# A change to a kernel

A Trainium2 kernel in Tile. Each change is traced through the code before it is run; then its result is given, and at the end why.

## The inputs

From the reference program:

~~~python
D_MODEL = 1024
BATCH = 1
SEQ = 256
DEPTH = 2
N_MIXERS = 2
EPS = 1e-6
LRU_WIDTH = 1280
LRU_BLOCKS = 10
LRU_BLOCK_W = LRU_WIDTH // LRU_BLOCKS
LRU_CONV = 4
LRU_C = 8.0
N_HEADS = 16
HEAD_DIM = 64
N_KV = 4
GROUP = N_HEADS // N_KV
N_BRANCH = 3
CMP_BLOCK = 32
CMP_STRIDE = 16
CMP_HIDDEN = 256
SEL_BLOCK = 64
N_SELECT = 8
WINDOW = 512
Q_BLOCK = 64
FORCED_BONUS = 1e4
NEG = -1e30
Q_COLS = N_HEADS * HEAD_DIM
KV_COLS = 2 * N_KV * HEAD_DIM
NSA_IN = Q_COLS + N_BRANCH * KV_COLS + N_BRANCH * N_HEADS
D_FF = 3072
FFN_CONV = 3
GRID_W = 64
CTX_LEN = 256
CONV_W = 512
CONV_K = 31
NA_HEADS = 8
NA_W = NA_HEADS * HEAD_DIM
NA_KH_MAX = 8
NA_KW = 16
NA_QCW = 16
NA_KCW = 32
NA_NCB = GRID_W // NA_QCW
GQA_Q_HEADS = 8
GQA_KV_HEADS = 2
GQA_Q_W = GQA_Q_HEADS * HEAD_DIM
GQA_KV_W = GQA_KV_HEADS * HEAD_DIM
Q_BLOCK_2 = 128
FFN_HIDDEN = ((8 * D_MODEL + 767) // 768) * 256
ROPE_THETA = 10000.0
NEG_2 = -1e30
IN_WIDTH = sum(IN_SPLITS)
_drawn_inputs = setup_inputs
def setup_inputs(seed=0):
    out = dict(first_inputs(seed))
    for name, value in second_inputs(seed + 1).items():
        if name != "x":
            out[name + "_2"] = value
    return out
def setup_inputs(seed=0):
    import zlib
    import numpy as np
    out = dict(_drawn_inputs(seed))
    spreads = {}
    factors = {'lru_gate_b': 3.116,
     'nsa_cmp_b1': 8.0,
     'ffn_conv_b': 3.666,
     'b_mod_2': 4.288,
     'norm1_g_2': 6.2,
     'norm2_g_2': 2.696,
     'conv_b_2': 8.0,
     'conv_ln_g_2': 6.082,
     'conv_ln_b_2': 8.0,
     'na_rpb_2': 8.0,
     'q_norm_g_2': 8.0,
     'k_norm_g_2': 8.0}
    for name, (base, spread) in spreads.items():
        noise = np.random.default_rng([zlib.crc32(name.encode()), seed]).standard_normal(out[name].shape)
        drawn = base * np.exp(spread * noise) if base else spread * noise
        out[name] = __import__('jax').numpy.asarray(drawn.astype(out[name].dtype))
    for name, factor in factors.items():
        out[name] = (out[name] * factor).astype(out[name].dtype)
    return out
~~~

## The kernel

This version passes the check below. Parts that the changes do not touch are left out, as marked.

~~~python
import numpy as np
import concourse.bass as bass
import concourse.tile as tile
from concourse import mybir
F32 = mybir.dt.float32
F32R = mybir.dt.float32r
AF = mybir.ActivationFunctionType
ALU = mybir.AluOpType
PSUM = bass.MemoryType.PSUM
EPS = 1e-6
NEG = -1e30
T = 256
# ... lines 13 to 34 left out
def constants():
# ... lines 36 to 50 left out
    qs = np.zeros((128, 8), np.float32)
    ho = head_order()
    for i in range(8):
        for hf in range(2):
# ... lines 55 to 65 left out
    tt = np.arange(256)
# ... lines 67 to 69 left out
        hf, w = dd // 32, dd % 32
# ... lines 71 to 94 left out
def pack(inp):
# ... lines 96 to 165 left out
    rp = np.concatenate([g["na_rpb_2"].reshape(2, 8, 465), np.full((2, 8, 1), NEG, f32)], axis=2)
    rp = rp[:, :, ix.reshape(2, 128, 256)]
    d["rpb"] = rp.reshape(2, 4, 2, 2, 128, 256).transpose(0, 1, 4, 3, 2, 5)
    for l in range(2):
        w = g["w_in_2"][l]
        a, nq_, nk_, nv, gq_, gk_, gv, gt = 0, 1024, 1536, 2048, 2560, 3072, 3200, 3328
        tiles = tcols(gk_, 1)
# ... lines 173 to 182 left out
              for h in range(2)]
        d[f"w_v{l}"] = np.stack([wide(w, c) for c in vt])
        gro = np.concatenate([np.arange(64 * h, 64 * h + 64) for j in range(4) for h in (j, 4 + j)])
        br = np.stack([g["w_conv_out_2"][l], g["w_na_out_2"][l], g["w_gqa_out_2"][l][gro]])
        d[f"w_br{l}"] = br.reshape(3, 4, 128, 4, 256).transpose(3, 0, 2, 1, 4).reshape(4, 3, 128, 1024)
        d[f"w_out{l}"] = out_pieces(g["w_out_2"][l], (4, 4))
        d[f"w_ffn_in{l}"] = mtiles(g["w_ffn_in_2"][l], [t for f in range(22) for t in (
            np.arange(128 * f, 128 * f + 128), np.arange(2816 + 128 * f, 2944 + 128 * f))])
        d[f"w_ffn_out{l}"] = out_pieces(g["w_ffn_out_2"][l], (4, 4, 4, 4, 2, 4))
    return d
def build(tc, A, out, stop=99):
    from contextlib import ExitStack
    nc = tc.nc
    act = nc.scalar.activation
    copy = nc.scalar.copy
    mm = nc.tensor.matmul
    tt = nc.vector.tensor_tensor
    stt = nc.vector.scalar_tensor_tensor
    ts = nc.vector.tensor_scalar
    AX = mybir.AxisListType.X
    def pool(name, bufs=1, side="left", **kw):
        return tc.tile_pool(name=name, bufs=bufs, side=side, reuse_waits="tile", **kw)
    with ExitStack() as es:
        cp = es.enter_context(pool("cp"))
        wp = es.enter_context(pool("wp"))
        sp = es.enter_context(pool("sp"))
# ... lines 209 to 211 left out
        nc.sync.dma_start(vec[:, 0:VEC["nsa_g"][0]], A["vec"][:, 0:VEC["nsa_g"][0]])
        for i in range(4):
            nc.sync.dma_start(x[:, 2 * i:2 * i + 2], A["xT"][:, 2 * i:2 * i + 2])
        def late_loads():
            nc.sync.dma_start(cst, A["cst"])
            nc.sync.dma_start(vec[:, VEC["nsa_g"][0]:NV], A["vec"][:, VEC["nsa_g"][0]:NV])
# ... lines 218 to 220 left out
        def C(name, a=0, b=None):
            o, n = CST[name]
            return cst[:, o + a:o + (n if b is None else b)]
        ident = C("ident")
        one2 = C("ones")
        epst = cp.tile([128, 1], F32, name="epst")
        nc.vector.memset(epst, EPS)
        mods = [[cp.tile([128, 48], F32, name=f"mod{l}{s}") for s in range(2)] for l in range(2)]
        extra, wturn = [], [0]
# ... lines 230 to 238 stand in the diff
            tt(l[:, :w], raw[:, :w], h[:, :w].bitcast(F32), op=ALU.subtract)
            return h[:, :w], l[:, :w]
        def mview(ch, k):
            return [c.rearrange("p (k c) -> p k c", k=k) for c in ch]
        def mtile(ap):
            return mview(wtile(ap), 8)
        def mm3(ps, w, xx, start, stop):
            mm(ps, w[0], xx[0], start=start, stop=False, skip_group_check=True)
            mm(ps, w[0], xx[1], start=False, stop=False, skip_group_check=True)
            return mm(ps, w[1], xx[0], start=False, stop=stop, skip_group_check=True)
        def mm3_halves(pss, ws, xs, first=True):
            for j, (a, b) in enumerate(((0, 0), (0, 1), (1, 0))):
                for hf in range(2):
                    r = slice(hf * 64, hf * 64 + 64)
                    mm(pss[hf], ws[a][r], xs[b][r], start=first and j == 0, stop=j == 2, skip_group_check=True)
        def proj(ps, ch, xs, n=slice(0, T), first=True):
            for k in range(8):
                last = mm3(ps, [c[:, k] for c in ch], [a[:, k, n] for a in xs], first and k == 0, k == 7)
# ... lines 257 to 261 left out
        def rsqrt_small(pl, src, n, scale, nm):
            r = pl.tile([128, n], F32, name=nm, bufs=2)
            v = pl.tile([128, n], F32, name=nm + "v", bufs=2)
            t = pl.tile([128, n], F32, name=nm + "t", bufs=2)
            act(r, src, AF.Sqrt, scale=scale, bias=epst)
            ts(v, src, scale, EPS, op0=ALU.mult, op1=ALU.add)
            nc.vector.reciprocal(r, r)
            tt(t, r, r, op=ALU.mult)
            tt(t, t, v, op=ALU.mult)
            ts(t, t, -0.5, 1.5, op0=ALU.mult, op1=ALU.add)
            tt(r, r, t, op=ALU.mult)
            return r
        def col_sums(ps, o, src, first, last, ncols=T):
            for t in range(ncols // 128):
                mm(ps[:, o + 2 * t:o + 2 * t + 2], src[:, 128 * t:128 * t + 128], one2, start=first and t == 0,
                   stop=last, skip_group_check=True)
        def spread(ps, r, c0, ntok, first=True):
            for t in range(ntok):
                last = mm(ps[:, 128 * t:128 * t + 128], r[:, c0 + 2 * t:c0 + 2 * t + 1].to_broadcast([128, 128]), ident,
                          start=first and t == 0, stop=True, skip_group_check=True)
# ... lines 282 to 288 stand in the diff
        def ac_ps(nm="ac"):
            return pmm.tile([128, 512], F32, name=nm, tag="ac", bufs=4)
        xgh = p1.tile([128, 8, T], F32R, name="xgh")
        xgl = p1.tile([128, 8, T], F32R, name="xgl")
        xs = (xgh, xgl)
        class Norm:
            def __init__(self, gname, gi):
                self.g, self.gi = gname, gi
                self.ps = mm_ps("nps")
            def pair(self, i):
                for k in (2 * i, 2 * i + 1):
                    g = V(self.g, self.gi + k)
                    act(xgh[:, k], x[:, k], AF.Identity, scale=g)
                    stt(xgl[:, k], x[:, k], g, xgh[:, k].bitcast(F32), op0=ALU.mult, op1=ALU.subtract)
# ... lines 303 to 306 left out
                sq = sp.tile([128, 2, T], F32, name="sq", bufs=2)
                act(sq, x[:, 2 * i:2 * i + 2], AF.Square)
                if i < 3:
                    nc.gpsimd.tensor_tensor(self.acc, self.acc, sq, op=ALU.add)
                else:
                    self.sq = sq
            def finish(self, inst):
                with tc.issue_after(inst.ins):
                    for k in range(2):
                        col_sums(self.ps, 0, self.acc[:, k], k == 0, False)
                        col_sums(self.ps, 0, self.sq[:, k], False, k == 1)
# ... lines 318 to 320 left out
                copy(self.rstd, self.ps[:, 256:512])
        def out_mm(acc, w, y, m, first, last):
            mm3(acc[m // 2][:, (m % 2) * T:(m % 2) * T + T], [c[:, m * 128:m * 128 + 128] for c in w], y,
                first and m % 2 == 0, last)
        def out_proj(acc, ws, ys, first, last, on_pair=None):
            if not last:
                for w, y, f in zip(ws, ys, (first, False)):
# ... lines 328 to 346 left out
        def modulation():
# ... lines 348 to 355 left out
            def steps(l):
                for g in range(3):
                    ps = pmm.tile([128, 512], F32, name="gm", tag="gm", bufs=1)
# ... lines 359 to 367 left out
                    pt = pmm.tile([128, 512], F32, name="gm", tag="gm", bufs=1)
# ... lines 369 to 378 left out
        with pool("lru") as lp:
            nm = Norm("lru_g", 0)
# ... lines 381 to 423 left out
                raw = wp.tile([128, 1024], F32, name="raw", tag="raw", bufs=3)
# ... lines 425 to 444 left out
            for j in range(5):
                ps = mm_ps()
                for i in range(2):
                    n = 2 * j + i
                    ch = w_x[0] if n == 0 else mtile(A["lru_in"][n])
# ... lines 450 to 463 left out
                for i in range(2):
                    n = 2 * j + i
                    pg = ac_ps("pg")
# ... lines 467 to 482 left out
            nm = None
            for j in range(5):
                s = slice(2 * j, 2 * j + 2)
                tt(yb[:, s], yb[:, s], xc[:, s], op=ALU.mult)
                hs = split2(yb[:, s])
                ws = [wtile(A["lru_out"][2 * j + kk]) for kk in range(2)]
                if j == 4:
                    nm = Norm("ffn_g", 0)
                out_proj(acc, ws, [[a[:, kk] for a in hs] for kk in range(2)], j == 0, j == 4, nm and nm.pair)
        gemv = modulation()
        with tc.high_priority(offset=-100000):
# ... lines 494 to 497 left out
        def conv_ffn(l, nm, next_norm):
            with pool(f"ffn{l}") as fp:
# ... lines 500 to 506 left out
                for j in range(13):
                    cur = None
                    if j < 12:
# ... lines 510 to 521 left out
                        for i in range(2):
                            f = 2 * j + i
                            act(cv[:, i], ap[:, i, 2:258], AF.Identity, scale=V("ffn_cw", 72 * l + 48 + f),
                                bias=V("ffn_cb", 24 * l + f))
# ... lines 526 to 535 left out
                        cur = (fh, fl)
                    if prev is not None:
                        ws = [wtile(A[f"ffn_out{l}"][2 * (j - 1) + kk]) for kk in range(2)]
                        if j == 12:
                            nxt = next_norm()
# ... lines 541 to 546 left out
        nm = conv_ffn(0, nm, lambda: Norm("nsa_g", 0))
        if stop == 2:
            return finish()
        with pool("nsa") as np_, ExitStack() as ph:
            px = ph.enter_context(pool("nsx"))
            hrtok = np_.tile([128, 4], F32, name="hrtok")
            w2 = np_.tile([128, 256], F32, name="w2")
# ... lines 554 to 574 left out
            for kv in range(2):
                ps = in_pair(2 * kv)
                st = px.tile([128, 2, T], F32, name="st", bufs=2)
# ... lines 578 to 586 left out
                for hf in range(2):
                    pp = pos[:, 8 * hf:8 * hf + 8].unsqueeze(2).unsqueeze(3).to_broadcast([128, 8, 4, 15])
                    tt(dst[:, 8 * hf:8 * hf + 8, :, 0:15], v[:, :, :, hf:hf + 15, 0], pp, op=ALU.add)
            ph_ps = ac_ps("ph")
            def compress_part(q):
                w1 = []
# ... lines 593 to 608 left out
            def values(br):
                pv = [mm_ps(f"pv{q}") for q in range(2)]
                for k0, nk in ((0, 3), (3, 3), (6, 2)):
                    ch = mview(wtile(A["nsa_v"][br, :, 280 * k0:280 * (k0 + nk)], 280 * nk), nk)
# ... lines 613 to 623 left out
            qh = np_.tile([128, 8, T], F32R, name="qh")
            ql = np_.tile([128, 8, T], F32R, name="ql")
# ... lines 626 to 646 left out
            pt = ac_ps("pt")
# ... lines 648 to 679 left out
            def cmp_attention(p):
                hs = slice(8 * p, 8 * p + 8)
# ... lines 682 to 707 left out
            qs = (qh, ql)
            def attention(i):
# ... lines 710 to 714 left out
                for br in range(2):
                    ss = [mm_ps("s") for _ in range(2)]
# ... lines 717 to 731 left out
                for hf in range(2):
                    for br in range(2):
                        act(p0[:, hf, br], p0[:, hf, br], AF.Exp, bias=mx[:, hf, 0, br:br + 1],
                            accum_out=ls[:, hf, 0, br:br + 1])
                        act(p1_[:, hf, br], p1_[:, hf, br], AF.Exp, bias=mx[:, hf, 1, br:br + 1],
                            accum_out=ls[:, hf, 1, br:br + 1])
# ... lines 738 to 755 left out
                po = ac_ps("po")
# ... lines 757 to 770 left out
            for i in range(8):
# ... lines 772 to 776 left out
                if i == 3:
                    ws = [wtile(A["nsa_out"][k]) for k in range(4)]
                    for m in range(4):
                        po = pmm.tile([128, 512], F32, name="gm", tag="gm", bufs=1)
# ... lines 781 to 785 left out
            for j in (2, 3):
                ws = [wtile(A["nsa_out"][2 * j + kk]) for kk in range(2)]
                if j == 3:
                    nm = Norm("ffn_g", 8)
# ... lines 790 to 795 left out
        hs = (hh, hl)
# ... lines 797 to 806 left out
        def behind(inst):
            return ExitStack() if inst is None else tc.issue_after(inst.ins)
        class Stats:
# ... lines 810 to 812 left out
            def tile(self, k):
                if k == 0:
                    act(self.acc, self.src[:, 0], AF.Square)
                    return
                sq = sp.tile([128, 2, T], F32, name="sq", bufs=2)[:, 0]
                act(sq, self.src[:, k], AF.Square)
                (nc.gpsimd if k < 7 else nc.vector).tensor_tensor(self.acc, self.acc, sq, op=ALU.add)
                if k == 1:
                    act(sp.tile([128, 1], F32, name="pre"), self.src[:, 0, 0:1], AF.Sqrt, scale=0.0, bias=epst)
# ... lines 822 to 828 left out
        class FinalNorm:
            def __init__(self):
                self.ps = mm_ps("fps")
            def pair(self, i):
                for k in (2 * i, 2 * i + 1):
# ... lines 834 to 836 left out
                    sq = sp.tile([128, 2, T], F32, name="sq", bufs=2) if k else self.acc
# ... lines 838 to 842 left out
            def finish(self, inst):
# ... lines 844 to 855 left out
                self.gm = sp.tile([128, 8], F32, name="gm8")
# ... lines 857 to 860 left out
        for _ in gemv:
            pass
        with pool("cx0", side="right") as c0:
            cx = c0.tile([128, 8, T], F32, name="cx0")
            nc.sync.dma_start(cx, A["ctxT"])
            st = Stats(cx)
            for k in range(8):
                st.tile(k)
# ... lines 869 to 873 left out
        def mm_ps(nm="mm"):
            turn[0] += 1
            if turn[0] % 4 == 0:
                return pmm.tile([128, 512], F32, name=nm, tag="gm", bufs=1)
            return pmm.tile([128, 512], F32, name=nm, tag="mm", bufs=3)
# ... lines 879 to 884 left out
        def out_group(aps, ys, l, gate, streams, N, after=None):
            nk = len(ys)
# ... lines 887 to 899 left out
            ws = [mview(wtile(a), nk) for a in aps]
            stats = None
            for s in reversed(range(len(streams))):
                src = streams[s]
                before, stats = stats, Stats(src)
                n = slice(s * T, s * T + T)
                for m in range(8):
                    w, j = ws[m // pm_], m % pm_
                    ps = ac_ps("og")
                    for k in range(nk):
                        inst = mm3(ps[:, 0:T], [c[:, k, j * 128:j * 128 + 128] for c in w], [a[:, n] for a in ys[k]],
                                   k == 0, k == nk - 1)
                    stt(src[:, m], ps[:, 0:T], mods[l][s][:, gate + m:gate + m + 1], src[:, m],
                        op0=ALU.mult, op1=ALU.add)
                    stats.tile(m)
                    if before and m == 1:
                        after(s + 1, before.finish(inst))
            def begin(inst):
                after(0, stats.finish(inst))
                return stats.spread
            return begin
        def modulation_rows(gd, l):
            sc = []
            for s in range(2):
                cb = gd.tile([128, 1024], F32, name=f"cb{s}")
                nc.sync.dma_start(cb, A["cvec"][s:s + 1].to_broadcast([128, 1024]))
                th = gd.tile([128, 1024], F32, name="gj", bufs=1)
                act(th, cb, AF.Tanh, scale=0.5)
                stt(th, th, 1.0, cb, op0=ALU.add, op1=ALU.mult)
                ts(cb, th, 0.5, None, op0=ALU.mult)
                sc.append(cb)
            for m in range(48):
                w = gd.tile([128, 1024], F32, name="gr", bufs=2)
                nc.sync.dma_start(w, A["w_modT"][m])
                for s in range(2 if m < 16 else 1):
                    j = gd.tile([128, 1024], F32, name="gj", bufs=1)
                    stt(j, w, 1.0, sc[s], op0=ALU.mult, op1=ALU.mult, accum_out=mods[l][s][:, m:m + 1])
                yield
            for s in range(2):
                n = 48 if s == 0 else 16
# ... lines 940 to 945 stand in the diff
                    last = mm3(ps[:, n], [c[:, k] for c in ch], [a[:, k, n] for a in hs], first and k == 0, k == 7)
            return last
        def layer(l, e_cv, begin, after):
            nq = 2 if l == 0 else 1
            NQ = nq * T
            W = A[f"w_in{l}"]
# ... lines 952 to 957 stand in the diff
            cvp = e_cv.enter_context(pool(f"cv{l}"))
            ofp = e_of.enter_context(pool(f"of{l}"))
            la = e_la.enter_context(pool(f"la{l}"))
            y = cvp.tile([128, 4, NQ], F32, name="y")
            of = [y] + [ofp.tile([128, 4, NQ], F32, name=f"of{b}") for b in (1, 2)]
            vv = la.tile([128, 4, 640], F32, name="vv")
            cwh = cvp.tile([128, 124], F32, name="cwh")
            ts(cwh, V("cw", 124 * l, 124), 0.5, None, op0=ALU.mult)
            pk = ac_ps("gk")
            ch = mtile(W[0])
            V_PIECES = ((0, 3), (3, 3), (6, 2))
            vch = [mview(wtile(A[f"w_v{l}"][0, :, 320 * k0:320 * (k0 + n)], 320 * n), n) for k0, n in V_PIECES]
            pv = [mm_ps(f"pv{q}") for q in range(4)]
            def v_mm(pv, q, chs, kk):
                n = slice(q * 128, q * 128 + 128)
                w, c = chs[kk // 3], kk % 3
                mm(pv[q][:, :320], hh[:, kk, n], w[0][:, c], start=kk == 0, stop=False)
                mm(pv[q][:, :320], hh[:, kk, n], w[1][:, c], start=False, stop=False)
                mm(pv[q][:, :320], hl[:, kk, n], w[0][:, c], start=False, stop=kk == 7)
            sprd = begin(proj(pk[:, T:512], ch, hs, n=slice(T, 512)))
            for kk in range(8):
                v_mm(pv, 2, vch, kk)
            with behind(sprd):
                for kk in range(8):
                    v_mm(pv, 3, vch, kk)
            for kk in range(8):
                mm3(pk[:, 0:T], [c[:, kk] for c in ch], [a[:, kk, 0:T] for a in hs], False, kk == 7)
                for q in (0, 1):
                    v_mm(pv, q, vch, kk)
            for q in (2, 3, 0, 1):
                copy(vv[:, q, 0:320], pv[q][:, 0:320])
            if l == 0:
                fin.apply()
            with pool(f"gq{l}") as gp:
                raw = gp.tile([128, 5, 512], F32, name="raw5")
                pss = ac_ps("pss")
                first = [True]
                def head_sums(i, n, ps):
                    copy(raw[:, i, 0:n], ps[:, 0:n])
                    sq = gp.tile([128, 512], F32, name="hsq", bufs=1)
                    act(sq[:, 0:n], ps[:, 0:n], AF.Square)
                    for t in range(n // 128):
                        o = 8 * i + 2 * t
                        mm(pss[:, o:o + 2], sq[:, 128 * t:128 * t + 128], C("bones"), start=first[0], stop=True,
                           skip_group_check=True)
# ... lines 1003 to 1008 left out
                gkz = [gp.tile([128, 512], F32R, name=f"gk{i}") for i in range(2)]
# ... lines 1010 to 1018 left out
                def head_norm(i):
                    n = 512 if i == 0 else NQ
                    rw = raw[:, i, 0:n]
                    pb = ac_ps("hn")
                    for t in range(n // 128):
                        o = 8 * i + 2 * t
                        for hf in range(2):
                            mm(pb[hf * 64:hf * 64 + 64, 128 * t:128 * t + 128],
                               rq[:, o + hf:o + hf + 1].to_broadcast([128, 64]), ident,
                               start=t == 0, stop=True, skip_group_check=True)
                    stt(rw, rw, V("kn", l) if i == 0 else qg8, pb[:, 0:n], op0=ALU.mult, op1=ALU.mult)
                    pr = ac_ps("pr")
                    mm(pr[:, 0:T], C("rotm"), raw[:, i, 0:T], start=True, stop=True)
                    t = gp.tile([128, 512], F32, name="hsq", bufs=1)
# ... lines 1033 to 1036 left out
                copy(gkz[0], raw[:, 0])
                tt(gkz[1], raw[:, 0], gkz[0].bitcast(F32), op=ALU.subtract)
                for i in range(1, 5):
                    head_norm(i)
                vch = [mview(wtile(A[f"w_v{l}"][1, :, 320 * k0:320 * (k0 + n)], 320 * n), n) for k0, n in V_PIECES]
                pv = [mm_ps(f"pv{q}") for q in range(4)]
# ... lines 1043 to 1045 left out
                for q in range(4):
                    copy(vv[:, q, 320:640], pv[q][:, 0:320])
                ups = []
                for c in range(4):
                    u = cvp.tile([128, nq, 286], F32, name=f"up{c}")
                    nc.gpsimd.memset(u, 0.0)
                    ups.append(u)
                    pa = tile_proj(5 + 2 * c, NQ, mm_ps("ca"))
                    pb = tile_proj(6 + 2 * c, NQ, mm_ps("cb"))
                    th = la.tile([128, 512], F32, name="pp", bufs=4)
# ... lines 1056 to 1073 stand in the diff
                        act(yc, ups[c][:, :, 0:T], AF.Identity, scale=cwh[:, c:c + 1], bias=V("cb", 4 * l + c))
                        for k in range(1, 31):
                            stt(yc, ups[c][:, :, k:k + T], cwh[:, 4 * k + c:4 * k + c + 1], yc,
                                op0=ALU.mult, op1=ALU.add)
                            yield
                    nt = NQ // 128
                    pm = ac_ps("pm")
                    for c in range(4):
                        col_sums(pm, 0, y[:, c], c == 0, c == 3, NQ)
                    mt = cvp.tile([128, 8], F32, name="mt")
                    ts(mt[:, 0:2 * nt], pm[:, 0:2 * nt], -1.0 / 512, None, op0=ALU.mult)
                    pn = ac_ps("pn")
                    spread(pn, mt, 0, nt)
# ... lines 1087 to 1093 stand in the diff
                    r = rsqrt_small(sp, pq[:, 0:2 * nt], 2 * nt, 1.0 / 512, "rl")
                    pr = ac_ps("prl")
                    spread(pr, r, 0, nt)
                    hg = cvp.tile([128, 8], F32, name="hg")
                    ts(hg[:, 0:4], V("ln_g", 4 * l, 4), 0.5, None, op0=ALU.mult)
# ... lines 1099 to 1186 stand in the diff
                return ohp.tile([128, 4, NQ], F32R, name=nm, tag="o", bufs=5)
            def split(b):
                h, lo = o_tile(f"oh{b}"), o_tile(f"ol{b}")
                for c in range(4):
                    copy(h[:, c], of[b][:, c])
                    tt(lo[:, c], of[b][:, c], h[:, c].bitcast(F32), op=ALU.subtract)
                return h, lo
            osp = {b: split(b) for b in (2, 1)}
            e_of.close()
            if l == 0:
                cxt = e_cv.enter_context(pool("cx")).tile([128, 8, T], F32, name="cx")
                nc.sync.dma_start(cxt, A["ctxT"])
# ... lines 1199 to 1204 stand in the diff
                    w = mview(wtile(A[f"w_br{l}"][pr, b]), 4)
                    for mi in range(2):
                        gate(2 * pr + mi, b)
                        tg = tgs[2 * pr + mi, b]
                        pb = ac_ps("pb")
                        for k in range(4):
                            mm3(pb[:, 0:NQ], [c[:, k, mi * 128:mi * 128 + 128] for c in w],
                                [a[:, k] for a in osp[b]], k == 0, k == 3)
                        if b == 2:
                            last = stt(ym[:, mi], tg, 1.0, pb[:, 0:NQ], op0=ALU.add, op1=ALU.mult)
                        else:
                            stt(tg, tg, 1.0, pb[:, 0:NQ], op0=ALU.add, op1=ALU.mult)
                            last = tt(ym[:, mi], ym[:, mi], tg, op=ALU.add)
                        if parts is not None:
                            act(parts[0][:, mi], ym[:, mi], AF.Copy, scale=0.5)
                            stt(parts[1][:, mi], ym[:, mi], 0.5, parts[0][:, mi].bitcast(F32),
                                op0=ALU.mult, op1=ALU.subtract)
                        with tc.issue_after(last.ins):
                            for _ in range(PACE[l][2]):
                                next(conv, None)
# ... lines 1225 to 1227 left out
                for _ in conv:
                    pass
                osp[0] = split(0)
                for grp in range(2):
                    yh, yl = o_tile("yh"), o_tile("yl")
                    for i in range(2):
                        pr = 2 * grp + i
                        branch(pr, 0, (yh[:, 2 * i:2 * i + 2], yl[:, 2 * i:2 * i + 2]))
                    ys = [(yh[:, k], yl[:, k]) for k in range(4)]
                    st = out_group([A[f"w_out{l}"][4 * grp + k] for k in range(4)], ys, l, 16, sts, NQ,
                                   after=grp == 1 and (lambda s, r: norm_mod(streams[s], r, l, s, 2)) or None)
            e_oh.close()
            e_tg.close()
            with pool(f"gd{l}") as gd, pool(f"ff{l}") as fp:
                rows = modulation_rows(gd, 1) if l == 0 else iter(())
                f0 = 0
                for nf in (4, 4, 4, 4, 2, 4):
                    gh = fp.tile([128, 4, NQ], F32R, name="gh", bufs=2)
                    gl = fp.tile([128, 4, NQ], F32R, name="gl", bufs=2)
                    tiles = []
                    for i in range(nf):
                        chs = [mtile(A[f"w_ffn_in{l}"][2 * (f0 + i) + j]) for j in range(2)]
                        pss = [mm_ps("fg"), mm_ps("fu")]
                        if f0 + i < 2:
                            tiles.append((pss, chs))
                            last = None
                            if nq == 2:
                                with behind(sprd if i else None):
                                    last = proj_all(pss, chs, slice(T, 512))
                            if i == 0:
                                sprd = st(last)
                                continue
                            proj_all(tiles[0][0] + pss, tiles[0][1] + chs, slice(0, T), first=nq == 1)
                            ready = [(0, tiles[0][0]), (1, pss)]
                        else:
                            for ps, ch in zip(pss, chs):
                                proj(ps[:, 0:NQ], ch, hs, n=slice(0, NQ))
                            ready = [(i, pss)]
                        for j, (pg, pu) in ready:
                            th = fp.tile([128, NQ], F32, name="fth", bufs=2)
                            act(th, pg[:, 0:NQ], AF.Tanh, scale=0.5)
                            stt(th, th, 1.0, pg[:, 0:NQ], op0=ALU.add, op1=ALU.mult)
                            tt(th, th, pu[:, 0:NQ], op=ALU.mult)
                            act(gh[:, j], th, AF.Copy, scale=0.5)
                            done = stt(gl[:, j], th, 0.5, gh[:, j].bitcast(F32), op0=ALU.mult, op1=ALU.subtract)
                            with tc.issue_after(done.ins):
                                for _ in range(3):
                                    next(rows, None)
                    aps = [A[f"w_ffn_out{l}"][f0 + k] for k in range(nf)]
                    f0 += nf
                    if f0 == 22:
                        for _ in rows:
                            pass
                    st = out_group(aps, [(gh[:, k], gl[:, k]) for k in range(nf)], l, 40, sts, NQ,
                                   after if f0 == 22 else None)
            return st
        def last_norm(s, r):
            for k in range(8):
                stt(x[:, k], x[:, k], V("fin2_g", k), r, op0=ALU.mult, op1=ALU.mult)
                nc.sync.dma_start(out[:, k], x[:, k])
        streams = [x]
        with ExitStack() as e_cv:
            st = layer(0, e_cv, begin, lambda s, r: norm_mod(streams[s], r, 1, s, 1))
            if stop == 5:
# ... lines 1292 to 1298 stand in the diff
    import concourse.bacc as _bacc
    from concourse.bass_utils import run_bass_kernel_spmd as _run
    d = pack(inputs)
    nc = _bacc.Bacc("TRN2", target_bir_lowering=False, num_devices=1)
    arrays, A = {}, {}
    for name, a in d.items():
        a = np.ascontiguousarray(a)
        arrays[f"in_{name}"] = a
        A[name] = nc.dram_tensor(f"in_{name}", a.shape, mybir.dt.from_np(a.dtype), kind="ExternalInput").ap()
    out = nc.dram_tensor("out_0_dram", _OUT[0], F32, kind="ExternalOutput").ap()
    with tile.TileContext(nc, schedule_with_timeline_sim=True) as tc:
        build(tc, A, out)
# ... lines 1311 to 1313 left out
~~~

## The check

Each version is built for the chip and then run in the instruction-level simulator with its race detector on. The run must end, and the outputs must be finite and agree with the reference within bounds. A version can fail by a data race, a semaphore race, a deadlock, NaN or inf, wrong values, a read of memory that it has not written, or a refusal by the build. The simulator fills memory that was never written with NaN and refuses most reads of bytes that still belong to an earlier tile. Tile gives a tile its slot at its first write; tiles of one tag take their slots in the order in which the code first writes them, while other ready work may be reordered; a deadlock over slots is found when the kernel is built.

## Change 1, to the kernel above

~~~diff
--- before.py
+++ after.py
@@ -230,9 +230,9 @@
         def wtile(ap, w=1024):
             raw = wp.tile([128, 1024], F32, name="raw", tag="raw", bufs=3)
             nc.sync.dma_start(raw[:, :w], ap)
-            i = wturn[0] % (4 + len(extra))
+            i = wturn[0] % (3 + len(extra))
             wturn[0] += 1
-            pl, nb = (wp, 4) if i < 4 else (extra[0], len(extra))
+            pl, nb = (wp, 3) if i < 3 else (extra[0], len(extra))
             h = pl.tile([128, 1024], F32R, name="wh", tag="wh", bufs=nb)
             l = pl.tile([128, 1024], F32R, name="wl", tag="wl", bufs=nb)
             copy(h[:, :w], raw[:, :w])
@@ -282,7 +282,7 @@
             return last
         b1 = es.enter_context(ExitStack())
         p1 = b1.enter_context(pool("p1"))
-        extra[:] = [b1.enter_context(pool("w1"))] * 2
+        extra[:] = [b1.enter_context(pool("w1"))] * 3
         pmm = es.enter_context(pool("pmm", space=PSUM))
         def mm_ps(nm="mm"):
             return pmm.tile([128, 512], F32, name=nm, tag="mm", bufs=3)
@@ -940,6 +940,7 @@
                 tt(mods[l][s][:, :n], mods[l][s][:, :n], V("b_mod", 48 * l, n), op=ALU.add)
                 fold_gains(l, s)
         PACE = ((1, 2, 4), (3, 4, 4))
+        NF = ((5, 4, 10, 1), (12, 16, 20, 2))
         def proj_all(pss, chs, n, first=True):
             for k in range(8):
                 for ps, ch in zip(pss, chs):
@@ -952,6 +953,7 @@
             def tile_proj(i, n, ps):
                 proj(ps[:, 0:n], mtile(W[i]), hs, n=slice(0, n))
                 return ps
+            NTG = NF[l][2]
             v3 = lambda a: a.rearrange("p (s t) -> p s t", s=nq)
             e_tg, e_of, e_la, e_oh = ExitStack(), ExitStack(), ExitStack(), ExitStack()
             tgp = e_tg.enter_context(pool(f"tg{l}", side="right"))
@@ -1056,18 +1058,44 @@
                     act(th[:, 0:NQ], pb[:, 0:NQ], AF.Tanh, scale=0.5)
                     stt(u[:, :, 15:15 + T], v3(th[:, 0:NQ]), 1.0, v3(pa[:, 0:NQ]), op0=ALU.add, op1=ALU.mult)
                 tgs = {}
+                queue = []
+                turn2 = [0]
+                def tanh_gate(m, b):
+                    def use(ps):
+                        t = tgp.tile([128, NQ], F32, name="tg", bufs=NTG)
+                        act(t, ps, AF.Tanh, scale=0.5)
+                        tgs[m, b] = t
+                    return 21 + 3 * m + b, NQ, use
                 def gate(m, b):
-                    if (m, b) in tgs:
-                        return
-                    ps = tile_proj(21 + 3 * m + b, NQ, mm_ps("pg"))
-                    t = tgp.tile([128, NQ], F32, name="tg", bufs=6 if nq == 2 else 12)
-                    act(t, ps[:, 0:NQ], AF.Tanh, scale=0.5)
-                    tgs[m, b] = t
-                fill = [(m, b) for m in range(4) for b in range(3)][:6 if nq == 2 else 12]
-                def filler(n):
-                    for _ in range(n):
-                        if fill:
-                            gate(*fill.pop(0))
+                    if (m, b) not in tgs:
+                        i, n, use = tanh_gate(m, b)
+                        use(tile_proj(i, n, mm_ps("pg"))[:, 0:n])
+                def products():
+                    ahead = []
+                    while True:
+                        while queue and len(ahead) < 2:
+                            e = queue.pop(0)
+                            ahead.append((e, mtile(W[e[0]])))
+                        if not ahead:
+                            yield None
+                            continue
+                        (_, n, use), ch = ahead.pop(0)
+                        turn2[0] += 1
+                        if turn2[0] % 2:
+                            ps = pmm.tile([128, 512], F32, name="gm", tag="gm", bufs=1)
+                        else:
+                            ps = ac_ps("fi")
+                        for k in range(8):
+                            inst = mm3(ps[:, 0:n], [c[:, k] for c in ch], [a[:, k, 0:n] for a in hs], k == 0, k == 7)
+                            if k == 7:
+                                use(ps[:, 0:n])
+                            yield inst
+                units = products()
+                def filler(n, inst):
+                    with behind(inst):
+                        for _ in range(n):
+                            inst = next(units) or inst
+                    return inst
                 def conv_branch():
                     for c in range(4):
                         yc = v3(y[:, c])
@@ -1087,7 +1115,7 @@
                     pq = ac_ps("pq")
                     for c in range(4):
                         tt(y[:, c], pn[:, 0:NQ], y[:, c], op=ALU.add)
-                        sq = cvp.tile([128, 512], F32, name="lsq", bufs=2)
+                        sq = lnp[0].tile([128, 512], F32, name="lsq", bufs=2)
                         act(sq[:, 0:NQ], y[:, c], AF.Square)
                         col_sums(pq, 0, sq, c == 0, c == 3, NQ)
                         yield
@@ -1099,88 +1127,130 @@
                     ts(hg[:, 4:8], V("ln_b", 4 * l, 4), 0.5, None, op0=ALU.mult)
                     for c in range(4):
                         tt(y[:, c], pr[:, 0:NQ], y[:, c], op=ALU.mult)
-                        sq = cvp.tile([128, 512], F32, name="lsq", bufs=2)
+                        sq = lnp[0].tile([128, 512], F32, name="lsq", bufs=2)
                         act(sq[:, 0:NQ], y[:, c], AF.Tanh, scale=hg[:, c:c + 1], bias=hg[:, 4 + c:5 + c])
                         ts(y[:, c], y[:, c], hg[:, c:c + 1], hg[:, 4 + c:5 + c], op0=ALU.mult, op1=ALU.add)
                         stt(y[:, c], sq[:, 0:NQ], 1.0, y[:, c], op0=ALU.add, op1=ALU.mult)
                         yield
                 conv = conv_branch()
-                def attend(qs, ks_, vcols, o, bias, pace):
+                lnp, left = [None], [120]
+                def taps(n):
+                    for _ in range(min(n, left[0])):
+                        next(conv)
+                        left[0] -= 1
+                def scores(qs, ks_, st, q, ss):
+                    ks = slice(0, 512) if st == 0 else slice(T, 512)
+                    n0 = st * T + q * 128
+                    return mm3_halves([s[:, 0:512 - ks.start] for s in ss], [a[:, n0:n0 + 128] for a in qs],
+                                      [a[:, ks] for a in ks_])
+                def softmax(s, bias, nk, pace):
+                    p = la.tile([128, 512], F32, name="pp", bufs=4)
+                    sm = la.tile([128, 8], F32, name="sm", bufs=6)
+                    if bias is not None:
+                        nc.vector.tensor_tensor_reduce(
+                            p[:, 0:T], s[:, 0:T], bias, 1.0, -3e38, op0=ALU.add, op1=ALU.max, accum_out=sm[:, 0:1])
+                        nc.vector.tensor_reduce(sm[:, 1:2], s[:, T:512], axis=AX, op=ALU.max)
+                        ts(sm[:, 2:3], sm[:, 0:1], sm[:, 1:2], -1.0, op0=ALU.max, op1=ALU.mult)
+                        act(p[:, 0:T], p[:, 0:T], AF.Exp, bias=sm[:, 2:3], accum_out=sm[:, 3:4])
+                        act(p[:, T:512], s[:, T:512], AF.Exp, bias=sm[:, 2:3], accum_out=sm[:, 4:5])
+                        tt(sm[:, 5:6], sm[:, 3:4], sm[:, 4:5], op=ALU.add)
+                    else:
+                        nc.vector.tensor_reduce(sm[:, 1:2], s[:, 0:nk], axis=AX, op=ALU.max)
+                        ts(sm[:, 2:3], sm[:, 1:2], -1.0, None, op0=ALU.mult)
+                        act(p[:, 0:nk], s[:, 0:nk], AF.Exp, bias=sm[:, 2:3], accum_out=sm[:, 5:6])
+                    nc.vector.reciprocal(sm[:, 6:7], sm[:, 5:6])
+                    done = ts(p[:, 0:nk], p[:, 0:nk], sm[:, 6:7], None, op0=ALU.mult)
+                    with tc.issue_after(done.ins):
+                        taps(pace)
+                    return p
+                def flip(ps_, pts, q, nk, inst):
+                    with behind(inst):
+                        for p, pt in zip(ps_, pts):
+                            tp = ac_ps("tp")
+                            for k in range(0, nk, 128):
+                                nc.tensor.transpose(tp[:, k:k + 128], p[:, k:k + 128], ident)
+                            copy(pt[:, 0:nk // 128, q * 128:q * 128 + 128],
+                                 tp[:, 0:nk].rearrange("p (k t) -> p k t", t=128))
+                def values_out(pts, st, vcols, o):
+                    po = ac_ps("po")
+                    k0 = 0 if st == 0 else 2
+                    for k in range(k0, 4):
+                        for hf in range(2):
+                            c = vcols[hf]
+                            mm(po[hf * 64:hf * 64 + 64, 0:T], vv[:, k, c:c + 64], pts[hf][:, k - k0],
+                               start=k == k0, stop=k == 3, skip_group_check=True)
+                    copy(o[:, st * T:st * T + T], po[:, 0:T])
+                late = []
+                def attend(qs, ks_, vcols, o, bias, pace, nf):
                     for st in range(nq):
-                        ks = slice(0, 512) if st == 0 else slice(T, 512)
                         nk = 512 if st == 0 else T
-                        nkt = nk // 128
                         pts = [la.tile([128, 4, T], F32, name="pt", bufs=4) for _ in range(2)]
                         for q in range(2):
-                            n0 = st * T + q * 128
-                            ss = [mm_ps("s") for _ in range(2)]
-                            mm3_halves([s[:, 0:nk] for s in ss], [a[:, n0:n0 + 128] for a in qs], [a[:, ks] for a in ks_])
-                            for hf in range(2):
-                                s = ss[hf]
-                                p = la.tile([128, 512], F32, name="pp", bufs=4)
-                                sm = la.tile([128, 8], F32, name="sm", bufs=6)
-                                if bias is not None and st == 0:
-                                    nc.vector.tensor_tensor_reduce(
-                                        p[:, 0:T], s[:, 0:T], bias[:, q, hf], 1.0, -3e38,
-                                        op0=ALU.add, op1=ALU.max, accum_out=sm[:, 0:1])
-                                    nc.vector.tensor_reduce(sm[:, 1:2], s[:, T:512], axis=AX, op=ALU.max)
-                                    ts(sm[:, 2:3], sm[:, 0:1], sm[:, 1:2], -1.0, op0=ALU.max, op1=ALU.mult)
-                                    act(p[:, 0:T], p[:, 0:T], AF.Exp, bias=sm[:, 2:3], accum_out=sm[:, 3:4])
-                                    act(p[:, T:512], s[:, T:512], AF.Exp, bias=sm[:, 2:3], accum_out=sm[:, 4:5])
-                                    tt(sm[:, 5:6], sm[:, 3:4], sm[:, 4:5], op=ALU.add)
-                                else:
-                                    nc.vector.tensor_reduce(sm[:, 1:2], s[:, 0:nk], axis=AX, op=ALU.max)
-                                    ts(sm[:, 2:3], sm[:, 1:2], -1.0, None, op0=ALU.mult)
-                                    act(p[:, 0:nk], s[:, 0:nk], AF.Exp, bias=sm[:, 2:3], accum_out=sm[:, 5:6])
-                                nc.vector.reciprocal(sm[:, 6:7], sm[:, 5:6])
-                                done = ts(p[:, 0:nk], p[:, 0:nk], sm[:, 6:7], None, op0=ALU.mult)
-                                with tc.issue_after(done.ins):
-                                    for _ in range(pace):
-                                        next(conv, None)
-                                tp = ac_ps("tp")
-                                for k in range(nkt):
-                                    nc.tensor.transpose(tp[:, k * 128:k * 128 + 128], p[:, k * 128:k * 128 + 128], ident)
-                                copy(pts[hf][:, 0:nkt, q * 128:q * 128 + 128],
-                                     tp[:, 0:nk].rearrange("p (k t) -> p k t", k=nkt))
-                        po = ac_ps("po")
-                        k0 = 0 if st == 0 else 2
-                        for k in range(k0, 4):
-                            for hf in range(2):
-                                c = vcols[hf]
-                                mm(po[hf * 64:hf * 64 + 64, 0:T], vv[:, k, c:c + 64], pts[hf][:, k - k0],
-                                   start=k == k0, stop=k == 3, skip_group_check=True)
-                        copy(o[:, st * T:st * T + T], po[:, 0:T])
-                for i in range(4):
-                    qh = gp.tile([128, NQ], F32R, name="gqh", bufs=1)
-                    ql = gp.tile([128, NQ], F32R, name="gql", bufs=1)
+                            ss = [mm_s("s") for _ in range(2)]
+                            inst = scores(qs, ks_, st, q, ss)
+                            ps_ = [softmax(ss[hf], bias[:, q, hf] if bias is not None and st == 0 else None, nk, pace)
+                                   for hf in range(2)]
+                            step(inst, nf)
+                            late.append(lambda i, a=(ps_, pts, q, nk): flip(*a, i))
+                            if q == 1:
+                                late.append(lambda i, a=(pts, st, vcols, o): values_out(*a))
+                def step(inst, nf):
+                    todo, late[:] = late[:], []
+                    for i, f in enumerate(todo):
+                        if i == 0:
+                            inst = filler(nf, inst)
+                        f(inst)
+                def mm_s(nm):
+                    return pmm.tile([128, 512], F32, name=nm, tag="mm", bufs=3)
+                queue += [tanh_gate(m, b) for m in range(4) for b in range(3)][:NF[l][2]]
+                def gq_split(i):
+                    qh = gp.tile([128, NQ], F32R, name="gqh", bufs=2)
+                    ql = gp.tile([128, NQ], F32R, name="gql", bufs=2)
                     copy(qh, raw[:, 1 + i, 0:NQ])
                     tt(ql, raw[:, 1 + i, 0:NQ], qh.bitcast(F32), op=ALU.subtract)
-                    attend((qh, ql), gkz, [256, 576], of[2][:, i], None, PACE[l][0])
-                    filler(1)
-            with pool(f"na{l}") as gp:
-                kzs = [[gp.tile([128, 512], F32R, name=f"nk{b}{i}") for i in range(2)] for b in range(2)]
-                def na_proj(i):
-                    ps = tile_proj(13 + 2 * i, 512, mm_ps("nk"))
-                    kz = kzs[i % 2]
-                    copy(kz[0], ps)
-                    tt(kz[1], ps, kz[0].bitcast(F32), op=ALU.subtract)
-                    ps = tile_proj(14 + 2 * i, NQ, mm_ps("nq"))
-                    qh = gp.tile([128, NQ], F32R, name="nqh", bufs=2)
-                    ql = gp.tile([128, NQ], F32R, name="nql", bufs=2)
-                    act(qh, ps[:, 0:NQ], AF.Copy, scale=0.125)
-                    stt(ql, ps[:, 0:NQ], 0.125, qh.bitcast(F32), op0=ALU.mult, op1=ALU.subtract)
                     return qh, ql
-                nxt = na_proj(0)
+                nxt = gq_split(0)
                 for i in range(4):
-                    bias = gp.tile([128, 2, 2, T], F32, name="rpb", bufs=1)
-                    nc.sync.dma_start(bias, A["rpb"][l, i])
                     cur = nxt
                     if i < 3:
-                        nxt = na_proj(i + 1)
+                        nxt = gq_split(i + 1)
+                    attend(cur, gkz, [256, 576], of[2][:, i], None, PACE[l][0], NF[l][0])
+            with pool(f"na{l}") as gp:
+                nas = {}
+                def na_parts(i):
+                    def use_k(ps):
+                        kh = gp.tile([128, 512], F32R, name=f"nkh{i % 2}", bufs=1)
+                        kl = gp.tile([128, 512], F32R, name=f"nkl{i % 2}", bufs=1)
+                        copy(kh, ps)
+                        tt(kl, ps, kh.bitcast(F32), op=ALU.subtract)
+                        nas[i] = [(kh, kl)]
+                    def use_q(ps):
+                        qh = gp.tile([128, NQ], F32R, name="nqh", bufs=2)
+                        ql = gp.tile([128, NQ], F32R, name="nql", bufs=2)
+                        act(qh, ps, AF.Copy, scale=0.125)
+                        stt(ql, ps, 0.125, qh.bitcast(F32), op0=ALU.mult, op1=ALU.subtract)
+                        nas[i].append((qh, ql))
+                    return [(13 + 2 * i, 512, use_k), (14 + 2 * i, NQ, use_q)]
+                rest = queue[:]
+                queue[:] = na_parts(0)
+                while len(nas.get(0, ())) < 2:
+                    step(filler(8, None), 0)
+                for i in range(4):
+                    if i < 3:
+                        queue += na_parts(i + 1)
+                    queue += [rest.pop(0) for _ in range(min(NF[l][3], len(rest)))]
+                    bias = gp.tile([128, 2, 2, T], F32, name="rpb", bufs=3 - nq)
+                    nc.sync.dma_start(bias, A["rpb"][l, i])
+                    while i not in nas or len(nas[i]) < 2:
+                        filler(1, None)
+                    (ks_, cur) = nas[i]
                     c0 = (i // 2) * 320 + (i % 2) * 128
-                    attend(cur, kzs[i % 2], [c0, c0 + 64], of[1][:, i], bias, PACE[l][1])
-                    filler(1)
-            filler(12)
+                    attend(cur, ks_, [c0, c0 + 64], of[1][:, i], bias, PACE[l][1], NF[l][1])
+                queue += rest
+                while late:
+                    step(filler(8, None), 0)
+                while next(units):
+                    pass
             e_la.close()
             ohp = e_oh.enter_context(pool(f"oh{l}", side="right"))
             def o_tile(nm):
@@ -1199,6 +1269,7 @@
                 streams[1:] = [cxt]
             sts = streams[:nq]
             with pool(f"mg{l}") as mp:
+                lnp[0] = mp
                 yms = [mp.tile([128, 2, NQ], F32, name=f"ym{pr}") for pr in range(4)]
                 def branch(pr, b, parts=None):
                     ym = yms[pr]
@@ -1292,7 +1363,8 @@
                 return finish()
             if stop == 6:
                 return finish(streams[1])
-        with ExitStack() as e_cv:
+        with pool("w2") as w2, ExitStack() as e_cv:
+            extra[:] = [w2] * 2
             layer(1, e_cv, st, last_norm)(None)
 _OUT = ((128, 8, T), "float32")
 def kernel(**inputs):
~~~

### Trace

1. The diff, in its order.
   - `wtile`: the modulus goes from 4 to `3 + len(extra)`, and tags `wh` and `wl` in `wp` drop to 3 slots.
   - `w1`: `extra` holds three entries instead of two.
   - `NF` is new, and `NTG` sets `tg` bufs (10 for layer 0, 20 for layer 1).
   - Gates become the queue/`products()` generator. It uses `wh`/`wl`, PSUM tags `gm` (1) and `ac` (4), and `tg`.
   - `lsq` moves from `cvp` to `lnp[0]`.
   - `attend` is split into `scores`, `softmax`, `flip` and `values_out`, with a `late` list. `gqh`/`gql` get 2 bufs.
   - The `na` keys become `nkh0/1` and `nkl0/1`, one buf each. `rpb` bufs become `3 - nq`.
   - `lnp[0] = mp` is set in the merge pool.
   - Layer 1 runs with pool `w2` and `extra[:] = [w2] * 2`.

2. Weight slots by phase. In b1, 3 + 3 = 6 turns replace 4 + 2 = 6. `nb` is 3 for each pool and turns 3..5 go to `w1`, so rotation matches slots. The four `nsa_out` tiles held at `i == 3` fit in six. In layer 1, 3 + 2 = 5 with `nb = 2`, also consistent. In layer 0, `w1` belongs to `b1`. The lines that close `b1` and empty `extra` are left out. The printed layer 1 line installs a fresh `w2` of two entries, which would be a reduction if three `w1` entries were still live. The layer 0 count is therefore taken as 3.

3. Does `products()` overfill three slots? Trip 1 loads two tiles and pops one, so one is in use and one is ahead. After that product's k = 7, the next trip loads one more. That is the third slot, and the fourth load reuses the slot of a product whose 24 matmuls are already emitted. The generator keeps at most two unfinished tiles and no other `wtile` is called while it is active. `while next(units): pass` drains it before `gate` calls `mtile`. This closes.

4. Start of layer 0: `ch = mtile(W[0])` plus three `vch` pieces makes four tiles held. The third piece (k = 6, 7) must take a slot that one of the other three frees, such as `ch`'s. `ch` is last read by `mm3(pk[:, 0:T], ...)` at kk = 7, written after `v_mm(pv, 2, vch, 6)`. Is that a cycle? The `pk[:, 0:T]` matmuls need `hh[:, kk, 0:T]` and the already written bank `pk`, not the third piece. They are ready work and may be placed ahead of the v products. `behind(sprd)` binds only the q = 3 products. No forced cycle is shown here.

5. Conv counts. `left = [120]` and the taps are 4 × 30 yields, so `taps` stops exactly at the 120th yield. `pm`, `mt` and `lsq` come later. The next `next(conv, None)` is in `branch`, after `lnp[0] = mp`, so `lsq` never meets `None`. After the last yield of a taps call the fourth `yc` is complete, and `y` stays in `cvp`. Closed.

6. Attention. `late` holds `flip` q = 0, run by the next `step`. For the second `step`, q = 0's flip runs and q = 1's flip and `values_out` are queued. They run in the third step, before the next pair's flip. `pp` bufs 4: two p tiles are live until flipped, and two more are written before that, so 4 are live at most. The fifth is written after the flip of the first pair. `pt` bufs 4 covers two streams' pairs. `values_out` of the older pair is emitted before the third pair's first write, in `flip`. Slots suffice.

7. Neighbourhood keys. `na_parts(i + 1)` is queued when i starts. Parity slot `nkh0` is rewritten for i = 2 during i = 1, after all scores of i = 0 are emitted. `use_k` writes the whole [128, 512] and `use_q` writes NQ before `nas[i]` is read; the `while` loop assures both. At i = 0, `rest` is already empty for layer 0 and contributes no gate. Everything written is read under its own name.

8. `tg` in layer 0: ten slots, and the queue lists the first ten of (m, b), up to (3, 0). The left-out branch order uses b = 2 and b = 1 first, as `osp` holds only these. `gate(3, 2)` comes after (0, 2), (1, 2), (2, 2) have released slots if pr is walked in order. The remaining gates then fit. `w_br` tiles are read within their own loop, so three weight slots serve `branch`, where one `w` and one gate tile are live.

9. Now `out_group` in layer 0 with `grp == 1`, `nk = 4`, four `aps` and `streams` of length 2. The line is `ws = [mview(wtile(a), nk) for a in aps]`. Each 1024-column piece at nk = 4 holds 256 columns, thus two m, so `pm_` is 2 and the pieces serve m = 0-1, 2-3, 4-5, 6-7. Streams run `for s in reversed(...)`: s = 1 over m = 0..7, then s = 0 over m = 0..7. Each piece is read in both passes. `after` is set, so this is the path needing `stats` even if the left-out lines give other groups another one.

10. Slots by hand. ws[0], ws[1], ws[2] take the three `wh` and three `wl` slots. `copy(h[:, :w], ...)` for ws[3] is a fourth first write of tag `wh` and needs a release. The earliest candidate is ws[0], whose last readers are s = 0, m = 0 and 1. ws[1] and ws[2] are likewise read again at s = 0.

11. Can those s = 0 matmuls move forward as in step 4? Each takes `ps = ac_ps("og")`, tag `ac` with 4 slots, whose first writes follow code order. The tile for s = 0, m = 0 is first written after the tiles for s = 1, m = 6 and m = 7. The s = 1, m = 6 matmul reads `ws[3]`. The chain is ws[3] write → release of one of ws[0..2] → s = 0 matmul → its `og` tile after s = 1, m = 6 → ws[3] written. That is a closed cycle. With 4 slots every piece has its own place, so it did not arise before.

12. Other four-tile spots: the FFN's first two pairs hold four tiles, but their 0:T products use banks already written and could move forward. The last `ffn_out` group (nf = 4, `after` set) repeats step 9. Layer 1, with five slots and one stream, is free of it.

13. Weighing: the slot cycle of steps 9 to 11 holds on every schedule and is met at build time. It rests on `extra` being empty in layer 0, which the `w2` line supports though the clearing line is left out. No data fault was found in the new attention, conv or gate code. The forecast is a deadlock over `wh`/`wl` slots.

Verdict before the run: it deadlocks (chance of passing: 13 in 100).

### Result

The version deadlocked.

~~~text
DeadlockException: Deadlock detected!
Tile wh_12500 (needed by I-12502, InstTensorCopy from kernel.py::238) is waiting for a slot of tag 'wh' (without tag= or offset=, a tile's tag is its name) of pool 'wp' (bufs=3); all of that tag's slots are held by wh_12482, wh_12488, wh_12494.
Tile raw_12945 (needed by I-12946, InstDMACopy from kernel.py::232) is waiting for a slot of tag 'raw' (without tag= or offset=, a tile's tag is its name) of pool 'wp' (bufs=3); all of that tag's slots are held by raw_12498, raw_12836, raw_12842.
Tile gr_13133 (needed by I-13134, InstDMACopy from kernel.py::933) is waiting for a slot of tag 'gr' (without tag= or offset=, a tile's tag is its name) of pool 'gd0' (bufs=2); all of that tag's slots are held by gr_13121, gr_13127.
Tile gj_13117 (needed by I-13118, InstActivation from kernel.py::927) is waiting for a slot of tag 'gj' (without tag= or offset=, a tile's tag is its name) of pool 'gd0' (bufs=1); all of that tag's slots are held by gj_13111.
If the tiles on a line above must be live at the same time, raise bufs= for their tag or give some of them another tag.
  line 1381, in kernel: with tile.TileContext(nc, schedule_with_timeline_sim=True) as tc:
~~~

## Trying a fix

Steps 9 to 11 name the fault. wh_12500 is ws[3] of out_group in layer 0; wh_12482, wh_12488 and wh_12494 are ws[0] to ws[2], kept for s = 0. Loading the pieces inside each stream's pass removes that hold, also for the last ffn_out group, without space.

~~~diff
--- before.py
+++ after.py
@@ -898,9 +898,9 @@
                                 op0=ALU.mult, op1=ALU.add)
                 return None
-            ws = [mview(wtile(a), nk) for a in aps]
             stats = None
             for s in reversed(range(len(streams))):
                 src = streams[s]
                 before, stats = stats, Stats(src)
+                ws = [mview(wtile(a), nk) for a in aps]
                 n = slice(s * T, s * T + T)
                 for m in range(8):
~~~

Within one pass ws[0] is last read at m = 1, before any product needs ws[3], so three slots rotate and no og tile closes a cycle. SBUF totals stay as they were. The first two FFN pairs still hold four tiles, but their 0:T products can move forward. What remains is a fault hidden later, in layer 1 or in the space total; a pass is more likely than not. Chance of passing: 76 in 100.

The patched version passed the check.

The pass confirms that the hold across both passes was the fault. The patch cures it, and reaches the last `ffn_out` group as well. The forecast's m = 1 for `ws[0]` uses a `pm_` of 2, whose line is left out; the printed indexing, with four pieces of 256 columns for eight values of m, allows no other value. Given up is the sharing of pieces between streams in the groups that reach this line: with two streams each of their pieces is loaded and split twice. The four tiles of the first two FFN pairs needed no mending. The patched version was not run on a chip.

## Why change 1 failed

Tiles of one tag are first written in code order, so an `og` tile of the second pass cannot precede one of the first pass. Other ready work may move, but these matmuls may not. The rule comes from the check's own slot statement, and the order of the tiles from the code. Before the change, `(wp, 4) if i < 4` gave each of the four pieces a slot.

On a chip. The build stops while the instructions are being ordered, so no program exists and nothing reaches a chip.

The trace in hindsight. The forecast was right, by the real cause. Steps 9 to 11 decided it. Two details elsewhere are false, and neither touches the forecast. Step 1 gives the old modulus as 4, but the diff shows `4 + len(extra)`. Step 5 says that the taps end at the 120th yield with the fourth `yc` complete. The `softmax` calls ask for 32 × 1 + 32 × 2 = 96 taps in layer 0 and 16 × 3 + 16 × 4 = 112 in layer 1, so the limit of 120 is never reached, and `branch` runs the rest. Its conclusion holds, since `lnp[0] = mp` is set before those calls.

Steps 2 and 13 took `extra` as empty in layer 0, though the clearing line is left out. The message supports it: four consecutive weight tiles all fall to pool `wp`, `bufs=3`.

Step 4's view of the layer start is borne out, as the patched version passed with that code unchanged. So is step 12's view of the first FFN pairs. Step 12's second place, the last `ffn_out` group, was not reached by the failing build. The patched version ends its hold by the same line, so no run showed that place failing alone.

To carry over. When a change lowers the slots of a rotating weight tag, count for each phase the tiles that are held at once, and check whether their last reads must wait for work that needs the missing tile, as here through the first writes of another tag. Include phases where an auxiliary pool is no longer open.
